# A change to a kernel

A Trainium2 kernel in raw Bass. Each change is traced through the code before it is run; then its result is given, and at the end why.

## The inputs

From the reference program:

~~~python
D_MODEL = 1024
BATCH = 1
SEQ = 256
DEPTH = 1
DEC_BATCH = 8
DEC_SEQ = 1
PAST_LEN = 2048
PAGE_SIZE = 128
N_MEM = 256
SB_HEADS = 8
SB_HEAD_DIM = 64
SB_WIDTH = SB_HEADS * SB_HEAD_DIM
SB_BLOCK = 128
SB_SCALE = SB_HEAD_DIM ** -0.5
SB_BIAS_INIT = -6.0
MEM_HEADS = 4
MEM_HEAD_DIM = 128
MEM_WIDTH = MEM_HEADS * MEM_HEAD_DIM
MEM_SCALE = MEM_HEAD_DIM ** -0.5
RW_HEADS = 8
RW_HEAD_DIM = 64
RW_WIDTH = RW_HEADS * RW_HEAD_DIM
DECAY_LORA = 64
AAA_LORA = 64
GATE_LORA = 128
RW_SPLITS = (RW_WIDTH, RW_WIDTH, RW_WIDTH, DECAY_LORA, AAA_LORA, GATE_LORA)
RW_SHIFT_WIDTH = sum(RW_SPLITS)
RW_GN_EPS = 64e-5
N_EXPERTS = 32
TOP_K = 4
D_FF = D_MODEL
SWIGLU_ALPHA = 1.702
SWIGLU_LIMIT = 7.0
MOE_BLOCK = 128
DN_ALPHA = (2 * DEPTH) ** 0.25
DN_BETA = (8 * DEPTH) ** -0.25
LN_EPS = 1e-5
IN_SPLITS = (SB_WIDTH, SB_WIDTH, SB_WIDTH, MEM_WIDTH, RW_SHIFT_WIDTH, D_MODEL, D_MODEL, D_MODEL)
IN_WIDTH = sum(IN_SPLITS)
kernel_name = 'stickbreak_rwkv7_memxattn_moe_deepnorm_step'
~~~

The reference program's inputs, by name, type and shape:

~~~text
x_prompt: float32 [1, 256, 1024]
x_sample: float32 [8, 1, 1024]
cache_sb_k: float32 [1, 160, 128, 8, 64]
cache_sb_v: float32 [1, 160, 128, 8, 64]
cache_mem_k: float32 [1, 8, 256, 4, 128]
cache_mem_v: float32 [1, 8, 256, 4, 128]
state_rw_shift: float32 [1, 8, 1792]
state_rw_wkv: float32 [1, 8, 8, 64, 64]
page_table: int32 [8, 16]
mem_prompt: float32 [1, 256, 1024]
w_in: float32 [1, 1024, 6912]
sb_bias: float32 [1, 8]
mu_rw: float32 [1, 1792]
w_decay0: float32 [1, 512]
w_decay2: float32 [1, 64, 512]
w_aaa0: float32 [1, 512]
w_aaa2: float32 [1, 64, 512]
w_gate2: float32 [1, 128, 512]
rw_k_k: float32 [1, 512]
rw_k_a: float32 [1, 512]
rw_r_k: float32 [1, 8, 64]
rw_gn_g: float32 [1, 512]
rw_gn_b: float32 [1, 512]
w_mem_kv: float32 [1, 1024, 1024]
w_sb_o: float32 [1, 512, 1024]
w_mem_o: float32 [1, 512, 1024]
w_rw_o: float32 [1, 512, 1024]
w_out: float32 [1, 1024, 1024]
ln1_g: float32 [1, 1024]
ln1_b: float32 [1, 1024]
w_router: float32 [1, 1024, 32]
b_router: float32 [1, 32]
w_gate_up: float32 [1, 32, 1024, 2048]
b_gate_up: float32 [1, 32, 2048]
w_down: float32 [1, 32, 1024, 1024]
b_down: float32 [1, 32, 1024]
ln2_g: float32 [1, 1024]
ln2_b: float32 [1, 1024]
~~~

## The kernel

This version passes the check below. Parts that the changes do not touch are left out, as marked.

~~~python
from contextlib import ExitStack
import numpy as np
import concourse.bass as bass
from concourse import mybir
F32 = mybir.dt.float32
I32 = mybir.dt.int32
ALU = mybir.AluOpType
ACT = mybir.ActivationFunctionType
AX = mybir.AxisListType
P = 128
D = 1024
KT = D // P
# ... lines 13 to 195 left out
        self.eng, self.sem, self.at, self.n = eng, sem, 0, 0
# ... lines 197 to 201 left out
def build(nc, A, O):
# ... lines 203 to 205 left out
    with ctx:
# ... lines 207 to 209 left out
        def sem(name):
            if name not in sems:
                sems[name] = ctx.enter_context(nc.semaphore(name))
            return sems[name]
# ... lines 214 to 247 left out
        arena = sb("arena", [P, 19220])
# ... lines 249 to 292 left out
        h1 = ar(3072, 3, D)
# ... lines 294 to 316 left out
        halves = (slice(0, C), slice(C, P))
# ... lines 318 to 402 left out
        def _(sp):
# ... lines 404 to 497 left out
            for i, tt in enumerate(H1_ORDER):
                t0, rows = TOK[tt]
                dst = O["y_prompt"][0, t0:t0 + rows, :] if tt < 2 else O["y_sample"].rearrange("b s d -> (b s) d")
                for half in range(2):
                    c = slice(512 * half, 512 * half + 512)
# ... lines 503 to 506 left out
        def _(g):
            link = Chain(g, sem("pool_chain"))
            xs = A["x_prompt"][0].rearrange("(t p) d -> p t d", p=P)
            g.memset(ident[:], 0.0).then_inc(sem("pool_chain"), 1)
            g.memset(ones[:], 1.0).then_inc(sem("pool_chain"), 1)
            link.at = 2
            g.wait_ge(sem("pool_chain"), 2)
# ... lines 514 to 579 left out
                second_half(("K", u))
            for u in range(6):
                second_half(("V", u))
            def out(dst, src):
                g.dma_start(dst, src).then_inc(sem("out_done"), 16)
            n_out = 0
            for j in range(4):
                gone(g, ("shift_out", j))
            out(O["shift_prompt"][0], shout[0:1, :])
            out(O["shift_sample"][0], shout[1:9, :])
            n_out += 2
            for u in range(6, 12):
                second_half(("V", u))
            g.wait_ge(sem("out_done"), 16 * n_out)
            g.sem_inc(sem("arena_clear"), 1)
            for u in range(12, 32):
                second_half(("V", u))
            for tt in range(3):
                gone(g, ("kt", tt))
                gone(g, ("vt", tt))
            for nm, src in (("sb_k", ktok), ("sb_v", vtok)):
                out(O[nm + "_prompt"][0, 0].rearrange("(t p) h d -> p t (h d)", p=P), src[:, 0:2, :])
                out(O[nm + "_sample"][0].rearrange("b s h d -> b (s h d)"), src[0:NB, 2, :])
            for tt in range(2):
                gone(g, ("mkt", tt))
                gone(g, ("mv", tt))
            out(O["mem_k"][0, 0].rearrange("(t p) h d -> p t (h d)", p=P), mktok)
            out(O["mem_v"][0, 0].rearrange("(t p) h d -> p t (h d)", p=P), mvtok)
            n_out += 6
            g.wait_ge(sem("rw_clear"), 1)
            g.dma_start(SN[0:64].rearrange("v b t (hp k) -> v (b t hp) k", hp=2),
                        A["state_rw_wkv"][0].rearrange("b h v k -> v (b h) k")).then_inc(sem("state_in"), 16)
            g.wait_ge(sem("out_done"), 16 * n_out)
            g.sem_inc(sem("arena_clear"), 1)
            def gated(br, tiles):
                g.wait_ge(sem("gates_ready"), br + 1)
                for dt in tiles:
                    gone(g, ("o", br, dt))
                    if br == 0:
                        g.tensor_tensor(mergedT[:, dt, :], mergedT[:, dt, :], gate_at(dt), ALU.mult
                                        ).then_inc(sem("branch_summed"), 1)
                    else:
                        link(g.tensor_tensor(gate_at(dt), o_mem[dt % 3], gate_at(dt), ALU.mult))
                        g.tensor_tensor(mergedT[:, dt, :], mergedT[:, dt, :], gate_at(dt), ALU.add
                                        ).then_inc(sem("branch_summed"), 1)
            gated(0, range(KT))
            g.wait_ge(sem("kk_sq"), 1)
            for t in range(4):
                ins = g.tensor_tensor(S2[:, t], idd[:].unsqueeze(1).to_broadcast([P, NB, 64]),
                                      pT[:, 24 + t, NP_TOK:T].unsqueeze(2).to_broadcast([P, NB, 64]), ALU.mult)
            ins.then_inc(sem("s_v"), 1)
            g.wait_ge(*full_of(("vb", 3)))
            g.memset(blocks[0], 0.0).then_inc(sem("blocks_zero"), 1)
            for j in range(8):
                gone(g, ("so_out", j))
            g.dma_start(O["wkv_sample"][0].rearrange("b h v k -> v (b h) k"),
                        SN[0:64].rearrange("v b t (hp k) -> v (b t hp) k", hp=2)).then_inc(sem("out_done"), 16)
            n_out += 1
            g.wait_ge(sem("out_done"), 16 * n_out)
            g.sem_inc(sem("arena_clear"), 1)
            g.memset(blocks[1], 0.0).then_inc(sem("blocks_zero"), 1)
            for it in range(4):
                gated(1, [name[2] for place in PLACES for name in ending_at(it, place) if name[0] == "o"])
            gone(g, "wkv_out")
            for hp in range(2):
                g.dma_start(O["wkv_prompt"][0, 0].rearrange("(t hp) v k -> hp v t k", hp=2)[hp],
                            last_state[64 * hp:64 * hp + 64, :, 64 * hp:64 * hp + 64]).then_inc(sem("out_done"), 16)
            n_out += 2
            g.wait_ge(sem("out_done"), 16 * n_out)
            g.sem_inc(sem("chain_clear"), 1)
            g.wait_ge(sem("rw_tile"), 3)
            g.memset(h1[:, 2, :], 0.0).then_inc(sem("y_zero"), 1)
            for dst, nm in ((lng, "ln1_g"), (lnb, "ln1_b")):
                g.dma_start(dst, A[nm][0].partition_broadcast(P)).then_inc(sem("ln_in"), 16)
            g.dma_start(wr, A["w_router"][0].rearrange("(k p) e -> p k e", p=P)).then_inc(sem("router_in"), 16)
            g.dma_start(brt, A["b_router"][0].partition_broadcast(P)).then_inc(sem("ln_in"), 16)
            g.dma_start(xres[:, 0:2, :], A["x_prompt"][0].rearrange("(t p) d -> p t d", p=P)).then_inc(sem("ln_in"), 16)
            g.dma_start(xres[0:NB, 2, :], A["x_sample"].rearrange("b s d -> (b s) d")).then_inc(sem("ln_in"), 16)
            g.wait_ge(sem("router_in"), 16)
            for i, m in ((1, bwr), (0, gwr)):
# ... lines 660 to 673 stand in the diff
            g.sem_inc(sem("y_moved"), 1)
            g.wait_ge(sem("out_done"), 16 * n_out)
        @block.tensor
        def _(pe):
            opened = [0] * 8
            def start(name):
                b, use = G.where[name]
                assert opened[b] == use, name
                opened[b] += 1
                if use:
                    pe.wait_ge(free[b], use)
                return bank[b]
            def done(name, ins):
                ins.then_inc(full[G.where[name][0]], 1)
            mm = lambda out, l, r, first, last, **k: pe.matmul(out, l, r, start=first, stop=last, **k)
            tr = lambda out, src, rows=P: pe.transpose(out, src, ident[0:rows, 0:rows])
            def keep_warm(b, n):
                for _ in range(n):
                    mm(b[:, :], ident[:], ones[:].unsqueeze(1).to_broadcast([P, 4, P]), True, True)
            pe.wait_ge(sem("ident_ready"), 1)
            pe.wait_ge(sem("x_in"), 32)
            for k in range(KT):
                b = start(("xT", k))
                for tt, (t0, rows) in enumerate(TOK):
                    last = tr(b[:, t0:t0 + rows], xr[0:rows, tt, k * P:(k + 1) * P], rows)
                done(("xT", k), last)
            def q_broadcast(name, tile0, tok):
                b = start(name)
                for t in range(4):
                    last = mm(b[:, t * P:t * P + P], pT[:, tile0 + t, tok:tok + 1].to_broadcast([P, P]), ident[:], True, True)
                done(name, last)
            query_at = {8: 2, 13: 3, 18: 4, 23: 5, 28: 6}
            for c in range(8):
                if c == 2:
                    pe.wait_ge(sem("mem_in"), 16)
                    for k in range(KT):
                        b = start(("memT", k))
                        for tt in range(2):
                            last = tr(b[:, tt * P:tt * P + P], memr[:, tt, k * P:(k + 1) * P])
                        done(("memT", k), last)
                    pe.wait_ge(sem("param_in"), 176)
                    b = start("params")
                    done("params", tr(b[:, 0:58], prow[0:58, :], 58))
                    b = start("shift_in")
                    for t in range(RWT):
                        last = tr(b[:, NB * t:NB * t + NB], shrow[0:NB, t * P:t * P + P], NB)
                    done("shift_in", last)
                    pe.wait_ge(sem("tri_ready"), 1)
                    b = start("later")
                    done("later", mm(b[:, 0:P], in_order, turned_ge, True, True))
                if c == 1:
                    gone(pe, ("p", 3))
                    for q in range(2):
                        q_broadcast(("qb", q), Q0, NP_TOK + q)
                arrived(pe, ("win", c))
                w = slot(("win", c)).rearrange("p (k n) -> p k n", k=KT)
                if c == 0:
                    for k in range(KT):
                        gone(pe, ("xT", k))
                for ft in range(4 * c, min(4 * c + 4, FT)):
                    if ft in query_at:
                        q_broadcast(("qb", query_at[ft]), Q0, NP_TOK + query_at[ft])
                    b = start(("p", ft))
                    j = ft - 4 * c
                    for k in range(KT):
                        last = mm(b[:, 0:T], w[:, k, j * P:j * P + P], xT[:, k, :], k == 0, k == KT - 1)
                    done(("p", ft), last)
            def selection_sums(i):
                gone(pe, "later")
                pe.wait_ge(sem("sp_s"), i + 1)
                b = start(("cs_s", i))
                mm(b[:, 0:P], later, sb_.rearrange("p (a t h) -> p a t h", t=4, h=SBH)[:, :, 3, :], True, False)
                done(("cs_s", i), mm(b[:, 0:P], ones[:], spx.rearrange("p b n h -> p (b n h)"), False, True))
            selection_sums(0)
            arrived(pe, ("mkv", 0))
            w = slot(("mkv", 0)).rearrange("p (k n) -> p k n", k=KT)
            for k in range(KT):
                gone(pe, ("memT", k))
            for h in range(MH):
                b = start(("mk", h))
# ... lines 754 to 867 left out
            def low_rank(nm):
                rows = {"dec": slice(0, 64), "aaa": slice(64, 128), "gr": slice(0, 128)}[nm]
# ... lines 870 to 1037 left out
            def grams(n, nm):
                tt, hh = n
                bs = [start((nm, hp) + n) for hp in range(2)]
                for i, lr in enumerate({"g1": ("BA", "AB"), "g2": ("BR", "KA"), "g3": ("KR",)}[nm]):
                    for tl in range(2):
                        last = []
                        for hp in range(2):
                            rows = slice(64 * hp, 64 * hp + 64)
                            for cc, h in enumerate(halves):
                                cols = slice(tt * P + C * cc, tt * P + C * cc + C)
# ... lines 1048 to 1076 left out
            for it, n in enumerate(RW_PARTS):
# ... lines 1078 to 1123 left out
                def state_in_chunk(cc):
                    c = 2 * tt + cc
                    rows = slice(64 * cc, 64 * cc + 64)
# ... lines 1127 to 1134 left out
                def state_change(cc):
                    rows = slice(64 * cc, 64 * cc + 64)
# ... lines 1137 to 1279 left out
            def gather(n_before, ks=range(KT), first=False):
                if ks[0] == 0:
                    pe.wait_ge(sem("oneh_ready"), n_before + 1)
                for k in ks:
                    if first and k in (0, 4):
                        pe.wait_ge(sem("h1"), 3 + k // 4)
                    for tt in range(3):
                        last = mm(bank[k // 4][:, (k % 4) * P:(k % 4) * P + P], h1[:, tt, k * P:k * P + P],
# ... lines 1288 to 1292 left out
            def up(d, n, ei, j):
# ... lines 1294 to 1298 left out
                if j == 0:
                    for hf in range(2):
                        for x in range(2):
                            rows = slice(NE * (2 * hf + x), NE * (2 * hf + x) + NE)
# ... lines 1303 to 1422 left out
        def _(act):
            link = Chain(act, sem("act_chain"))
# ... lines 1425 to 1548 left out
            act.activation(LD[:, :, 0:256], T1[:, :, 0:256], ACT.Exp, scale=DECAY).then_inc(sem("act_chain"), 1)
            link.at = link.at + 1
            act.wait_ge(sem("act_chain"), link.at)
# ... lines 1552 to 1623 left out
            def norm_deviation(i):
                act.wait_ge(sem("mean"), i + 1)
                tt = H1_ORDER[i % 3]
                rows = TOK[tt][1]
                src, squares = (xres[0:rows, tt, :], h1[0:rows, tt, :]) if i < 3 else (yacc[0:rows, tt, :], ring[0:rows, 0, 0:D])
                link(act.activation(squares, src, ACT.Square, bias=st_[0:rows, 8 * tt + 3:8 * tt + 4],
                                    accum_out=st_[0:rows, 8 * tt + 1:8 * tt + 2]))
                act.activation(st_[0:rows, 8 * tt + 2:8 * tt + 3], st_[0:rows, 8 * tt + 1:8 * tt + 2], ACT.Sqrt,
                               scale=1.0 / D, bias=eps[0:rows, 1:2]).then_inc(sem("deviation"), 1)
# ... lines 1633 to 1692 left out
        def _(v):
# ... lines 1694 to 1927 left out
            pr = slice(0, 256)
# ... lines 1929 to 1966 left out
            def first_blocks(it):
                n = RW_PARTS[it]
                for hp in range(2):
                    u = slice(2 * hp, 2 * hp + 2)
# ... lines 1971 to 1979 left out
            def other_products(it):
                n = RW_PARTS[it]
                for hp in range(2):
                    u = slice(2 * hp, 2 * hp + 2)
# ... lines 1984 to 1987 left out
                for hp in range(2):
                    u = slice(2 * hp, 2 * hp + 2)
# ... lines 1990 to 2013 left out
            for it, n in enumerate(RW_PARTS):
                tt, hh = n
                if it < 2:
                    v.wait_ge(sem("blocks_zero"), it + 1)
                other_products(it)
                v.wait_ge(sem("T_ready"), it + 1)
                for lv in range(5):
                    if lv < 4:
                        next_level(it, lv + 1)
                        b = take(v, ("TX", lv) + n)
                        tt_(Tm, Tm, units(b), ALU.add).then_inc(freed_by(("TX", lv) + n), 1)
                        gone(v, ("TX", lv) + n)
                    b = take(v, ("XT", lv) + n)
                    if lv < 4:
                        tt_(Tt, Tt, units(b), ALU.add).then_inc(freed_by(("XT", lv) + n), 1)
                    else:
                        tt_(Tl, Tt, units(b), ALU.add).then_inc(sem("T_last"), 1)
                        for h in halves:
                            ins = tt_(Tfull[h, :, h], Tt[h], units(b)[h], ALU.add)
                        ins.then_inc(freed_by(("XT", lv) + n), 1)
                    gone(v, ("XT", lv) + n)
                    if it >= 2 and lv == 1:
                        centre(it - 2)
                    elif it == 3 and lv in (0, 2):
                        inverse_deviations(0, slice(lv, lv + 2))
                gone(v, ("Z",) + n)
                def decay_state(cc):
                    c = 2 * tt + cc
                    b = take(v, ("dS", cc) + n)
                    tt_(tS, b[:, 0:256].rearrange("p (a b) -> p a b", a=2), Sb[c % 3][:, 2 * hh:2 * hh + 2, :],
                        ALU.add).then_inc(freed_by(("dS", cc) + n), 1)
                    gone(v, ("dS", cc) + n)
                    tt_(Sb[(c + 1) % 3][:, 2 * hh:2 * hh + 2, :], tS, PM, ALU.mult).then_inc(sem("S_ready"), 1)
                    v.wait_ge(sem("S_ready"), 2 * it + cc + 1)
                for cc in range(2):
                    c = 2 * tt + cc
                    rows = slice(64 * cc, 64 * cc + 64)
                    if c == 0:
                        v.wait_ge(sem("arena_clear"), 3)
                    for tl in range(2):
                        ins = ts(PM[:, tl, :], blk[:], LD[:, 2 * hh + tl, C * c + C - 1:C * c + C], None, ALU.mult)
                    link(ins)
                    b = take(v, ("U", cc) + n)
                    tt_(Us.rearrange("p a b -> p (a b)")[rows], b[rows, 0:256], Zs.rearrange("p a b -> p (a b)")[rows],
                        ALU.add).then_inc(freed_by(("U", cc) + n), 1)
                    if cc == 0:
                        decay_state(0)
                if it < 3:
                    first_blocks(it + 1)
                decay_state(1)
            normed(0)
            inverse_deviations(1, slice(0, 2))
            normed(1)
            centre(2)
            inverse_deviations(2, slice(0, 2))
            normed(2)
            v.wait_ge(sem("gates_ready"), 3)
            v.wait_ge(sem("branch_summed"), 16)
            for dt in range(KT):
                b = take(v, ("o", 2, dt))
                tt_(gate_at(dt), b[:, 0:T], gate_at(dt), ALU.mult).then_inc(freed_by(("o", 2, dt)), 1)
                gone(v, ("o", 2, dt))
                link(tt_(mergedT[:, dt, :], mergedT[:, dt, :], gate_at(dt), ALU.add))
            v.sem_inc(sem("merged"), 1)
            stat_of = lambda tt, j: st_[0:TOK[tt][1], 8 * tt + j:8 * tt + j + 1]
            def norm_mean(tt, halves):
                if halves == 2:
                    ts(stat_of(tt, 3), stat_of(tt, 0), stat_of(tt, 5), -1.0 / D, ALU.add, ALU.mult).then_inc(sem("mean"), 1)
                else:
                    ts(stat_of(tt, 3), stat_of(tt, 0), -1.0 / D, None, ALU.mult).then_inc(sem("mean"), 1)
            natural = lambda a: a.rearrange("r (p k) -> r p k", k=KT)
            def normed_rows(tt, ks=slice(0, KT)):
                rows = TOK[tt][1]
                stt(h1[0:rows, tt, :].rearrange("r (k p) -> r p k", k=KT)[:, :, ks], natural(yacc[0:rows, tt, :])[:, :, ks],
                    stat_of(tt, 4), natural(lnb[0:rows, :])[:, :, ks], ALU.mult, ALU.add).then_inc(sem("h1"), 1)
            def scaled_rows(tt, ks):
                rows = TOK[tt][1]
                return stt(natural(yacc[0:rows, tt, :])[:, :, ks], natural(xres[0:rows, tt, :])[:, :, ks], stat_of(tt, 3),
                           natural(lng[0:rows, :])[:, :, ks], ALU.add, ALU.mult)
            def norm_apply(x, tt, i, g_, b_, ready):
                rows = TOK[tt][1]
                xr_, u = x[0:rows, tt, :], (yacc if i < 3 else h1)[0:rows, tt, :]
# ... lines 2096 to 2103 stand in the diff
                    scaled_logits(2)
                v.wait_ge(sem("deviation"), i + 1)
                link(v.reciprocal(s(4), s(2)))
                if i < 2:
                    normed_rows(tt)
                elif i > 2:
                    for half in range(2):
                        c = slice(512 * half, 512 * half + 512)
                        stt(xr_[:, c], u[:, c], s(4), b_[0:rows, c], ALU.mult, ALU.add).then_inc(sem(ready), 1)
            def scaled_logits(tt):
                rows = TOK[tt][1]
                b = take(v, ("logit", tt))
                l_ = lg[0:rows, tt, 0:NE]
                link(stt(l_, wr_sums[0:rows, 0, :], stat_of(tt, 3), b[0:rows, 0:NE], ALU.mult, ALU.add))
                stt(l_, l_, stat_of(tt, 4), wr_sums[0:rows, 1, :], ALU.mult, ALU.add).then_inc(freed_by(("logit", tt)), 1)
                gone(v, ("logit", tt))
            mxv = mx8.rearrange("p (t j) -> p t j", j=8)
            v.memset(lg, 0.0)
            link(v.memset(by_tile, 1.0))
            v.memset(by_tile[:, :, 0:1], 0.0)
            v.memset(by_tile[:, :, NE:], 0.0)
            link(v.memset(pos, -1.0))
            v.wait_ge(sem("ln_in"), 80)
            def begin_sums(i):
                tt = H1_ORDER[i]
                rows = TOK[tt][1]
                v.wait_ge(sem("h1"), (1, 2, 4)[i])
                ts(natural(yacc[0:rows, tt, :]), h1[0:rows, tt, :].rearrange("r (k p) -> r p k", k=KT), ALPHA, None,
                   ALU.mult).then_inc(sem("y_begun"), 1)
            for i, tt in enumerate(H1_ORDER):
                rows = TOK[tt][1]
                if tt == 2:
                    v.wait_ge(sem("y_zero"), 1)
                    b = take(v, "res_s")
                    for half in range(2):
                        c = slice(512 * half, 512 * half + 512)
                        link(stt(xres[0:rows, tt, c], xres[0:rows, tt, c], ALPHA, b[32 * half:32 * half + rows, :], ALU.mult, ALU.add))
                        ins = stt(xres[0:rows, tt, c], xres[0:rows, tt, c], 1.0, b[64 + 32 * half:64 + 32 * half + rows, :],
                                  ALU.mult, ALU.add, accum_out=stat_of(tt, (0, 5)[half]))
                        if half == 0:
                            link(ins)
                    ins.then_inc(freed_by("res_s"), 1)
                    gone(v, "res_s")
                else:
                    for half in range(2):
                        b = take(v, ("res", tt, half))
                        c = slice(512 * half, 512 * half + 512)
                        stt(xres[0:rows, tt, c], xres[0:rows, tt, c], ALPHA, b[0:rows, :], ALU.mult, ALU.add,
                            accum_out=stat_of(tt, (0, 5)[half])).then_inc(freed_by(("res", tt, half)), 1)
                        if (tt, half) == (1, 0):
                            scaled_logits(0)
                            v.memset(wt, 0.0)
                            for t2 in (2, 0):
                                v.max(mxv[:, t2, :], lg[:, t2, 0:NE])
                    for half in range(2):
                        gone(v, ("res", tt, half))
                norm_mean(tt, 2)
                norm_apply(xres, tt, i, lng, lnb, "h1")
                if i < 2:
                    begin_sums(i)
                if i == 0:
                    b = take(v, "router_sums")
                    v.tensor_copy(wr_sums[:, 0, :], b[:, 0:NE])
                    tt_(wr_sums[:, 1, :], b[:, NE:2 * NE], brt, ALU.add).then_inc(freed_by("router_sums"), 1)
                    gone(v, "router_sums")
            scaled_logits(1)
            L, E, S_, W_, N_ = (a[:, :, 0:NE] for a in (lg, tmpE, sel, wt, pos))
            each = lambda a: a.unsqueeze(2).to_broadcast([P, 3, NE])
            stat = lambda j: st_[:, :].rearrange("p (t j) -> p t j", j=8)[:, :, j]
            link(v.max(mxv[:, 1, :], L[:, 1, :]))
            ts(stat(0), mxv[:, :, 0], -1.0, None, ALU.mult).then_inc(sem("logits"), 1)
            tt_(W_, L, each(mxv[:, :, 3]), ALU.is_equal)
            link(tt_(S_, L, each(mxv[:, :, 3]), ALU.is_gt))
            link(v.reduce_sum(stat(1), S_, AX.X))
            ts(stat(2), stat(1), -1.0, 4.0, ALU.mult, ALU.add)
            flat = lambda a: a.rearrange("p t e -> p (t e)")
            link(v.tensor_tensor_scan(flat(pos), flat(by_tile), flat(wt), 0.0, ALU.mult, ALU.add))
            link(tt_(N_, N_, each(stat(2)), ALU.is_le))
            link(tt_(W_, W_, N_, ALU.mult))
            link(tt_(S_, S_, W_, ALU.add))
            v.sem_inc(sem("sel_ready"), 1)
            normed_rows(1, slice(0, 4))
            b = take(v, "rank")
            stt(pos[:, 0:2, 0:NE], b[:, 0:2 * NE].rearrange("p (t e) -> p t e", t=2), 1.0, sel[:, 0:2, 0:NE], ALU.add, ALU.mult)
            stt(pos[0:NB, 2, 0:NE], b[0:NB, 2 * NE:3 * NE], 1.0, sel[0:NB, 2, 0:NE], ALU.add, ALU.mult).then_inc(freed_by("rank"), 1)
            gone(v, "rank")
            def one_hot(p, n_before, first=False):
                if not first:
                    v.wait_ge(sem("gathered"), n_before * 2)
                tt_(oneh, iota[:].unsqueeze(1).unsqueeze(1).to_broadcast([P, 3, 2, CAP]),
                    pos[:, :, bass.ds(2 * p, 2)].unsqueeze(3).to_broadcast([P, 3, 2, CAP]), ALU.is_equal
                    ).then_inc(sem("oneh_ready"), 1)
            def pair(p, it, gathers, more=True):
                for ei in range(2):
                    ins = v.tensor_copy(pick_e[ei], id32[:, bass.ds(2 * p + ei, 1)].to_broadcast([P, CAP]))
                ins.then_inc(sem("pick_ready"), 1)
                v.wait_ge(sem("onewT_full"), it + 1)
                v.wait_ge(sem("oneh_ready"), gathers)
                tt_(onew, oneh, wt[:, :, bass.ds(2 * p, 2)].unsqueeze(3).to_broadcast([P, 3, 2, CAP]), ALU.mult
                    ).then_inc(sem("onew_ready"), 1)
                v.wait_ge(sem("onew_ready"), it + 1)
                if more:
                    one_hot(p + 1, gathers)
                def swiglu(u):
                    g_, l_, h_, s_ = gb[u % 2], lb[u % 2], hb[u % 2], sg[u % 2]
                    chunk = bank[2 + u % 2]
                    v.wait_ge(sem("chunk_done"), it * 12 + (6 * (u // 2) + 4))
                    ts(g_, chunk[:, 0:512:2], LIMIT, None, ALU.min).then_inc(sem("g_ready"), 1)
                    ts(l_, chunk[:, 1:512:2], LIMIT, -LIMIT, ALU.min, ALU.max).then_inc(sem("swiglu_step"), 1)
                    v.wait_ge(sem("swiglu_step"), it * 8 + (2 * u + 1))
                    v.wait_ge(sem("g_ready"), it * 4 + (u + 1))
                    stt(l_, l_, 1.0, g_, ALU.add, ALU.mult).then_inc(sem("swiglu_step"), 1)
                    v.wait_ge(sem("swiglu_step"), it * 8 + (2 * u + 2))
                    v.wait_ge(sem("sg_ready"), it * 4 + (u + 1))
                    tt_(h_, l_, s_, ALU.mult).then_inc(sem("h_ready"), 1)
                swiglu(0)
                swiglu(1)
                v.wait_ge(sem("scatter_added"), it * 6 + 6)
                for i, (b, tt, half) in enumerate(((0, 0, 0), (1, 0, 1), (7, 1, 0), (0, 1, 1))):
                    c = slice(512 * half, 512 * half + 512)
                    v.wait_ge(sem("scatter_full"), it * 5 + (i + 1))
                    tt_(yacc[:, tt, c], yacc[:, tt, c], bank[b][:, :], ALU.add).then_inc(sem("scatter_added"), 1)
                v.wait_ge(sem("scatter_full"), it * 5 + 5)
                for half in range(2):
                    c = slice(512 * half, 512 * half + 512)
                    tt_(yacc[0:NB, 2, c], yacc[0:NB, 2, c], bank[1][64 * half:64 * half + NB, :], ALU.add
                        ).then_inc(sem("scatter_added"), 1)
# ... lines 2231 to 2237 stand in the diff
            link(v.reduce_sum(stat(3), E, AX.X))
            link(v.reciprocal(stat(4), stat(3)))
            link(tt_(W_, E, each(stat(4)), ALU.mult))
            v.sem_inc(sem("weights_ready"), 1)
            begin_sums(2)
            v.wait_ge(sem("y_begun"), 3)
            v.sem_inc(sem("scatter_added"), 6)
            b = take(v, "count")
            v.reduce_max(st_[:, 5:6], b[:, 0:NE], AX.X).then_inc(freed_by("count"), 1)
            gone(v, "count")
            v.tensor_copy(flag[:], st_[:, 5:6]).then_inc(sem("flag_ready"), 1)
            with v.Fori(0, NE // 2 - 1) as p:
                pair(p, p, p + 1)
            pair(NE // 2 - 1, NE // 2 - 1, NE // 2, False)
            v.wait_ge(sem("chunk_done"), 12 * (NE // 2))
            v.tensor_copy(ysb[64:128, 512:D], bank[5][0:64, :]).then_inc(sem("y_part"), 1)
            v.wait_ge(sem("flag_ready"), 1)
            over = v.value_load(flag[0:1, 0:1], min_val=0, max_val=T)
            with v.If(over > CAP):
                with v.Fori(0, ROUNDS) as r:
                    ts(pos, pos, float(-CAP), None, ALU.add).then_inc(sem("pos_moved"), 1)
                    v.wait_ge(sem("pos_moved"), r + 1)
                    one_hot(0, r * (NE // 2 + 1) + NE // 2)
                    with v.Fori(0, NE // 2) as p:
                        pair(p, (r + 1) * (NE // 2) + p, (r + 1) * (NE // 2 + 1) + p)
                v.wait_ge(sem("scatter_added"), 6 * (ROUNDS + 1) * (NE // 2) + 6)
            v.wait_ge(sem("scatter_added"), 6 * (NE // 2) + 6)
            v.wait_ge(sem("ln2_in"), 32)
            def residual(tt):
                rows = TOK[tt][1]
                if tt == 2:
                    v.wait_ge(sem("last_full"), 1)
                    for half in range(2):
                        c = slice(512 * half, 512 * half + 512)
                        ins = stt(yacc[0:NB, 2, c], yacc[0:NB, 2, c], 1.0, bank[3][64 * half:64 * half + NB, :], ALU.mult, ALU.add,
                                  accum_out=stat_of(tt, (0, 5)[half]))
                else:
                    for half in range(2):
                        c = slice(512 * half, 512 * half + 512)
                        v.wait_ge(sem("last_full"), 2 + 2 * tt + half)
                        ins = stt(yacc[:, tt, c], yacc[:, tt, c], 1.0, bank[((0, 1), (7, 2))[tt][half]][:, :], ALU.mult, ALU.add,
                                  accum_out=stat_of(tt, (0, 5)[half]))
                link(ins)
                norm_mean(tt, 2)
            residual(H1_ORDER[0])
            for i, tt in enumerate(H1_ORDER):
                if i < 2:
                    residual(H1_ORDER[i + 1])
                norm_apply(yacc, tt, 3 + i, ln2g, ln2b, "y_ready")
_INS = ["x_prompt", "x_sample", "cache_sb_k", "cache_sb_v", "cache_mem_k", "cache_mem_v", "state_rw_shift",
        "state_rw_wkv", "page_table", "mem_prompt", "w_in", "sb_bias", "mu_rw", "w_decay0", "w_decay2", "w_aaa0",
        "w_aaa2", "w_gate2", "rw_k_k", "rw_k_a", "rw_r_k", "rw_gn_g", "rw_gn_b", "w_mem_kv", "w_sb_o", "w_mem_o",
        "w_rw_o", "w_out", "ln1_g", "ln1_b", "w_router", "b_router", "w_gate_up", "b_gate_up", "w_down", "b_down",
        "ln2_g", "ln2_b"]
_OUTS = {"y_prompt": (1, 256, 1024), "y_sample": (8, 1, 1024), "sb_k_prompt": (1, 1, 256, 8, 64),
         "sb_v_prompt": (1, 1, 256, 8, 64), "mem_k": (1, 1, 256, 4, 128), "mem_v": (1, 1, 256, 4, 128),
         "shift_prompt": (1, 1, 1792), "wkv_prompt": (1, 1, 8, 64, 64), "sb_k_sample": (1, 8, 1, 8, 64),
         "sb_v_sample": (1, 8, 1, 8, 64), "shift_sample": (1, 8, 1792), "wkv_sample": (1, 8, 8, 64, 64)}
def kernel(**inputs):
    import concourse.bacc as bacc
    from concourse.bass_utils import run_bass_kernel_spmd
    nc = bacc.Bacc("TRN2", target_bir_lowering=False, num_devices=1)
    arrays, ins = {}, {}
    for name in _INS:
        a = np.ascontiguousarray(inputs[name])
        arrays[f"in_{name}"] = a
        ins[name] = nc.dram_tensor(f"in_{name}", a.shape, mybir.dt.from_np(a.dtype), kind="ExternalInput").ap()
    outs = {n: nc.dram_tensor(f"out_{n}", s, F32, kind="ExternalOutput").ap() for n, s in _OUTS.items()}
    build(nc, ins, outs)
    r = run_bass_kernel_spmd(nc, [arrays], core_ids=[0])
    return tuple(r.results[0][f"out_{n}"] for n in _OUTS)
~~~

## The check

Each version is built for the chip and then run in the instruction-level simulator with its race detector on. The run must end, and the outputs must be finite and agree with the reference within bounds. A version can fail by a data race, a semaphore race, a deadlock, NaN or inf, wrong values, a read of memory that it has not written, or a refusal by the build. The simulator fills memory that was never written with NaN and refuses most reads of bytes that still belong to an earlier tile.

## Change 1, to the kernel above

~~~diff
--- before.py
+++ after.py
@@ -660,14 +660,16 @@
                 g.tensor_tensor(m, wr, pcol[:, 42 + KT * i:42 + KT * i + KT].unsqueeze(2).to_broadcast([P, KT, NE]), ALU.mult
                                 ).then_inc(sem("router_scaled"), 1)
                 g.wait_ge(sem("router_scaled"), 2 - i)
-            g.wait_ge(sem("h1"), 4)
+            g.wait_ge(sem("lng_read"), 1)
             take(g, ("h1T", 1, 1))
             for r in range(4):
                 c0 = 1024 * (r // 2)
                 g.dma_start(bup[NE * r:NE * r + NE, :], A["b_gate_up"][0][:, c0:c0 + 1024]).then_inc(sem("bias_in2"), 16)
+            g.wait_ge(sem("deviation"), 3)
             link(g.memset(ysb, 0.0))
             g.dma_start(ysb[0:NE, :], A["b_down"][0]).then_inc(sem("bias_in2"), 16)
             g.memset(onewT, 0.0).then_inc(sem("onewT_clear"), 1)
+            g.wait_ge(sem("h1"), 4)
             for dst, nm in ((ln2g, "ln2_g"), (ln2b, "ln2_b")):
                 g.dma_start(dst, A[nm][0].partition_broadcast(P)).then_inc(sem("ln2_in"), 16)
             g.wait_ge(sem("bias_in2"), 80)
@@ -2096,8 +2098,9 @@
                 s = lambda j: stat_of(tt, j)
                 v.wait_ge(sem("mean"), i + 1)
                 if i == 2:
+                    scaled_rows(1, slice(0, 4))
                     move(("h1T", 1, 1), h1T[:, 4:8, P:2 * P], lambda b: b[:, :].rearrange("p (k n) -> p k n", k=4))
-                    scaled_rows(1, slice(0, 4))
+                    scaled_rows(1, slice(4, 8)).then_inc(sem("lng_read"), 1)
                 else:
                     stt(u, xr_, s(3), g_[0:rows, :], ALU.add, ALU.mult)
                 if i == 1:
@@ -2231,7 +2234,6 @@
                 swiglu(2)
                 swiglu(3)
             one_hot(0, 0, True)
-            link(scaled_rows(1, slice(4, 8)))
             normed_rows(1, slice(4, 8))
             v.wait_ge(sem("exp_logits"), 1)
             link(tt_(E, E, S_, ALU.mult))
~~~

### Trace

1. Hunks in order.
 - Pool queue: the wait before the `bup` DMAs changes from `h1` ≥ 4 to `lng_read` ≥ 1. A `deviation` ≥ 3 wait precedes the `ysb` memset, the `b_down` DMA and the `onewT` memset. `h1` ≥ 4 moves in front of the `ln2g`/`ln2b` DMAs.
 - Vector, `norm_apply` at i == 2: `scaled_rows(1, slice(0, 4))` goes above the `h1T` move. `scaled_rows(1, slice(4, 8))` follows it and increments `lng_read`.
 - Vector, after `one_hot(0, 0, True)`: the linked `scaled_rows(1, slice(4, 8))` is removed.

2. Which trip signals? `begin_sums` waits (1,2,4), and `v.max` handles tiles (2, 0) while tile 1 is in progress. `H1_ORDER` is therefore 0, 2, 1, so i == 2 is tile 1. That branch runs once: the second set of norms has i = 3..5. `lng_read` goes 0 to 1 once, with one printed wait of 1. No other increment could meet it.

3. Can the waits form a cycle? Pool waits for `lng_read`, which needs `mean` 3. Vector reaches that after `y_zero`, `ln_in` 80 and the router scaling, all issued by Pool before the new wait. `deviation` 3 comes from ACT after `mean` 3. `h1` 4 comes from Vector without needing `bup` in any printed line before it: the path has `rank`, `sel_ready`, and none of those printed waits names `bias_in2`, `onewT_clear` or `ln2_in`. `bias_in2` still gets at least the five increments of 16 shown and its wait stays after them. No cycle closes.

4. Count of `h1`: tile 0 gives 1, tile 2 gives 2, `normed_rows(1, slice(0, 4))` gives 3, `slice(4, 8)` gives 4. The increments are untouched, and PE's `3 + k // 4` still fits.

5. Does the early second half have its inputs? It reads `xres[:,1]`, `stat_of(1, 3)` and `lng`. `mean` ≥ 3 has been waited, and the mean is computed after the linked or freed residual writes: the `gone` calls for ("res", 1, half) precede `norm_mean`. `lng` is covered by `ln_in` ≥ 80. It writes columns k = 4..7 of yacc tile 1, disjoint from the first half, and `begin_sums` so far touched tiles 0 and 2. These are legal SBUF operands.

6. Does `normed_rows(1, slice(4, 8))` see finished yacc without the removed link? The Vector DRAIN alone does not make a read-after-write safe, per the Trainium skill's VectorE page. Between them stand `link(v.reciprocal(s(4), s(2)))` and many later links, each issued after the write on a strict FIFO engine. The skill also states that a semaphore or one intervening Vector op removes the staleness. The read is closed by that reciprocal link.

7. Were the statistics overwritten in between? `stat(0)`, `stat(1)` and `stat(2)` are rewritten after the logits, but `stat(3)` and `stat(4)` only after `normed_rows(1, slice(4, 8))`. The moved operation now reads column 3 even earlier; the normed rows read column 4 intact.

8. Does moving it ahead of the PSUM move hurt? The move reads a bank and writes `h1T`; `scaled_rows` writes yacc and reads neither. PE merely receives that bank later.

9. Are all readers of `lng` finished at `lng_read`? Trips 0 and 1 use it through `g_`, earlier in the same queue. Trip 2's two halves end at the increment, attached to the last reading instruction itself. No later printed line reads it: `normed_rows` reads `lnb`, and the second norms use `ln2g`. Bytes of `lng` are free for `bup`.

10. Are all readers of xres finished before `ysb` and `onewT`? Vector's last read is also step 9's instruction. ACT's Square reads xres tile 1; it is linked, then the Sqrt increments `deviation` to 3. PE's transposes are covered by `take(g, ("h1T", 1, 1))`, the last tile's second half, as matmuls complete in order. If these buffers reuse xres, every printed reader is covered.

11. Could `bup`, `ysb` or `onewT` lie over something that only `h1` ≥ 4 protected, such as `lnb`, `gwr`, `h1T` or the logit buffers? Logit matmuls of tile 1 may still be running at `deviation` 3. The arena map is left out, so this cannot be tested. `lnb` itself is read until `h1` 4, and the `ln2` DMAs keep that wait.

12. Pool order: `link(g.memset(ysb, 0.0))` still stands before the `b_down` DMA into rows 0:NE. The `onewT` memset keeps its signal, and starting earlier satisfies its consumers sooner. `y_moved` still follows `bias_in2` ≥ 80.

13. No fault follows from the printed lines. The riskiest new access is the `bup` DMA issued before `h1` 4; `scaled_rows(1, slice(4, 8)).then_inc(sem("lng_read"), 1)` closes it if it reuses `lng`, and `deviation` ≥ 3 closes the ACT side for `ysb`. The residual risk is the unseen layout. The forecast is a pass.

Verdict before the run: it passes the check (chance of passing: 77 in 100).

### Result

The version passed the check. It also gave the right result on a Trainium2 chip.

## Why change 1 passed

A near version failed with a data race:

~~~text
RaceCondition: Single-core race (core 0)
WRITE(arena) without proper synchronization with prior op READ(arena) which is Activation instruction #264, but this WRITE is only synchronized with Activation instructions through #262.
Prior Instruction I-9748 : ACT Activation wait:S[mean]>=3 out=[dt.float32@arena_set+4096:[[19220, 128], [1, 1024]], dt.float32@arena_set+12049:[[19220, 128], [1, 1]]] in=[dt.float32@arena_set+1024:[[19220, 128], [1, 1024]], dt.float32@arena_set+12051:[[19220, 128], [1, 1]], 1, 0] func=ActivationFunctionType.Square  update:S[act_chain]++1
[cut]
~~~

From that version to this one:

~~~diff
--- before.py
+++ after.py
@@ -666,4 +666,5 @@
                 c0 = 1024 * (r // 2)
                 g.dma_start(bup[NE * r:NE * r + NE, :], A["b_gate_up"][0][:, c0:c0 + 1024]).then_inc(sem("bias_in2"), 16)
+            g.wait_ge(sem("deviation"), 3)
             link(g.memset(ysb, 0.0))
             g.dma_start(ysb[0:NE, :], A["b_down"][0]).then_inc(sem("bias_in2"), 16)
~~~

The place where it could most easily have broken is Pool's write of `ysb`, now issued before `h1` reaches 4. The message puts the ACT Square's input at `arena_set+1024`, 1024 columns; `xres[0:rows, tt, :]` for tile 1 is the input of that Square, and it waits for `mean` ≥ 3.

`lng_read` is raised by Vector. It shows that Vector has finished reading `lng` and `xres`, but says nothing of ACT's Square of tile 1, which takes the same `mean` and runs beside Vector. The line that keeps it right is `g.wait_ge(sem("deviation"), 3)`: ACT links the Square, then raises `deviation` on the Sqrt.

The near version lacks only that line. Its write was synchronized with ACT only through #262, while the Square is #264. The message does not name the writing instruction; it is likely `g.memset(ysb, 0.0)`, the next one after the missing wait.

In the kernel before the change, `h1` ≥ 4 covered this: Vector waits for `deviation` before any `normed_rows` of that tile. The rule comes from the message and the code: a write over reused bytes needs the last read by every other engine known complete to the writing engine, here through its waits. The version also gave the right result on a chip.

The trace in hindsight. The forecast was right. Step 10 decided it: ACT's Square reads `xres` tile 1, is linked, and the Sqrt takes `deviation` to 3 before Pool writes `ysb`. Step 2 gives the wrong order, and step 4 repeats it: at i == 1 `scaled_logits(2)` reads `stat_of(2, 4)` before that trip's reciprocal, so tile 2 must have come at i == 0. `H1_ORDER` is 2, 0, 1, and `h1` takes 1 from tile 2 and 2 from tile 0; tile 1 is still last, so the forecast does not change. Step 11 rested on left-out lines, the arena map, and its doubt about buffers that only `h1` ≥ 4 guarded is settled by the passing run. Step 10's "if these buffers reuse xres" is supported by the near version's message, which shows a write racing with the Square that reads offset 1024. Step 13 ranked the `bup` DMA as the riskiest access, a guess about layout; the near version broke without the `deviation` wait, which step 13 did name for `ysb`.

To carry over. When a late wait is replaced by an earlier semaphore raised by one engine, list every engine that reads the reused bytes, and check that each has its own completion covered before the new write.
